# A change to a kernel

A Trainium2 kernel in raw Bass. Each change is traced through the code before it is run; then its result is given, and at the end why.

## The inputs

From the reference program:

~~~python
D_MODEL = 1024
BATCH = 1
SEQ = 256
DEPTH = 1
DEC_BATCH = 1
DEC_SEQ = 512
PAST_LEN = 128
POOL_WINDOWS = (2, 4, 8, 16)
N_POOL_GROUPS = 4
POOL_GROUP_DIM = D_MODEL // 8
POOL_DIM = N_POOL_GROUPS * POOL_GROUP_DIM
N_ATT_HEADS = 8
ATT_HEAD_DIM = D_MODEL // (2 * N_ATT_HEADS)
ATT_V_DIM = 2 * ATT_HEAD_DIM
ATT_DIM = N_ATT_HEADS * ATT_V_DIM
QKV_DIM = 3 * ATT_DIM
IN_DIM = POOL_DIM + QKV_DIM
ROPE_THETA = 10000.0
Q_BLOCK = 128
N_BRANCHES = 2
PEER_HEADS = 8
PEER_KEYS = 128
PEER_EXPERTS = PEER_KEYS * PEER_KEYS
PEER_TOPK = 16
PEER_KEY_DIM = 128
PEER_HALF = PEER_KEY_DIM // 2
TOKEN_CHUNK = 128
NORM_EPS = 1e-6
kernel_name = "hybrid_pool_diffattn_peer_encoder"
_drawn_inputs = setup_inputs
def setup_inputs(seed: int = 0) -> dict:
    key = jax.random.key(seed)
    ks = jax.random.split(key, 32)
    f32 = jnp.float32
    nrm = lambda k, shape, s: jax.random.normal(k, shape, dtype=f32) * s
    L, D = DEPTH, D_MODEL
    return {
        "x_prompt": nrm(ks[0], (BATCH, SEQ, D), 1.0),
        "x_sample": nrm(ks[1], (DEC_BATCH, DEC_SEQ, D), 1.0),
        "c_prompt": nrm(ks[2], (BATCH, D), 1.0),
        "c_sample": nrm(ks[3], (DEC_BATCH, D), 1.0),
        "w_ada": nrm(ks[4], (L, D, 6 * D), D ** -0.5),
        "b_ada": nrm(ks[5], (L, 6 * D), 0.02),
        "g_norm1": 1.0 + nrm(ks[6], (L, D), 0.02),
        "w_in": nrm(ks[7], (L, D, IN_DIM), D ** -0.5),
        "pool_w": nrm(ks[8], (L, N_POOL_GROUPS, POOL_GROUP_DIM, POOL_GROUP_DIM), POOL_GROUP_DIM ** -0.5),
        "pool_scale": 1.0 + nrm(ks[9], (L, POOL_DIM), 0.1),
        "w_pool_out": nrm(ks[10], (L, POOL_DIM, D), POOL_DIM ** -0.5),
        "lam_q1": nrm(ks[11], (L, ATT_HEAD_DIM), 0.1),
        "lam_k1": nrm(ks[12], (L, ATT_HEAD_DIM), 0.1),
        "lam_q2": nrm(ks[13], (L, ATT_HEAD_DIM), 0.1),
        "lam_k2": nrm(ks[14], (L, ATT_HEAD_DIM), 0.1),
        "g_sub": 1.0 + nrm(ks[15], (L, ATT_V_DIM), 0.02),
        "w_att_out": nrm(ks[16], (L, ATT_DIM, D), ATT_DIM ** -0.5),
        "w_gate": nrm(ks[17], (L, D, N_BRANCHES * D), D ** -0.5),
        "b_gate": nrm(ks[18], (L, N_BRANCHES * D), 0.02),
        "w_out": nrm(ks[19], (L, D, D), D ** -0.5),
        "g_norm2": 1.0 + nrm(ks[20], (L, D), 0.02),
        "w_peer_q": nrm(ks[21], (L, D, PEER_HEADS * PEER_KEY_DIM), D ** -0.5),
        "peer_keys": nrm(ks[22], (L, PEER_HEADS, 2, PEER_KEYS, PEER_HALF), PEER_HALF ** -0.5),
        "peer_u": nrm(ks[23], (L, PEER_EXPERTS, D), D ** -0.5),
        "peer_v": nrm(ks[24], (L, PEER_EXPERTS, D), PEER_HEADS ** -0.5),
        "g_final": 1.0 + nrm(ks[25], (D,), 0.02),
    }
def setup_inputs(seed=0):
    import zlib
    import numpy as np
    out = dict(_drawn_inputs(seed))
    spreads = {}
    factors = {'g_norm1': 3.728,
     'lam_k1': 3.525,
     'lam_q2': 3.7,
     'lam_k2': 4.762,
     'g_sub': 15.879,
     'b_gate': 7.79,
     'g_norm2': 9.541,
     'g_final': 7.405}
    for name, (base, spread) in spreads.items():
        noise = np.random.default_rng([zlib.crc32(name.encode()), seed]).standard_normal(out[name].shape)
        drawn = base * np.exp(spread * noise) if base else spread * noise
        out[name] = __import__('jax').numpy.asarray(drawn.astype(out[name].dtype))
    for name, factor in factors.items():
        out[name] = (out[name] * factor).astype(out[name].dtype)
    return out
~~~

## The kernel

This version passes the check below. Parts that the changes do not touch are left out, as marked.

~~~python
from contextlib import ExitStack
import numpy as np
import concourse.bass as bass
from concourse import mybir
F32 = mybir.dt.float32
F32R = mybir.dt.float32r
U32 = mybir.dt.uint32
ALU = mybir.AluOpType
ACT = mybir.ActivationFunctionType
AX = mybir.AxisListType
P = 128
D = 1024
KC = D // P
HEADS = 8
HALF = 64
TOPK = 16
SEQS = (256, 512)
SMAX = max(SEQS)
EPS = 1e-6
LAM_INIT = 0.2
WINDOWS = (2, 4, 8, 16)
PAD = 8
LROW = SMAX + 2 * PAD
STAGE = 64
PHASES = ((0, 1), (2, 3, 4))
GATHERED = 5
WIDTH = tuple(P * len(b) for b in PHASES)
Q_FIRST = (0, 4)
GROUP = (0, 0, 1, 1, 1, 1)
FIRST_STEPS = WIDTH[0] // 4
STEPS = 5 * P // 4
EARLY = 8
LAG = 2
TILE = KC * P
UNIT = 4 * TILE
UNITS_ADA = 12
# ... lines 37 to 43 stand in the diff
C_ID, C_ONE, C_ROT, C_IOTA, C_EDGE, C_N = 0, 128, 256, 384, 512, 512 + 4 * 16
V_G1, V_G2, V_BADA, V_BGATE, V_PSC, V_GSUB, V_LAM, V_N = 0, 8, 16, 64, 80, 84, 85, 85 + 4 * 64
def after(eng, sem, n):
    if isinstance(n, int) and n <= 0:
        return
    eng.wait_ge(sem, n)
def build(nc, consts, params, rope, keys, pool_w, g_final, x_t, weights, c_rows, table, rows_in, outs):
    with ExitStack() as ctx:
        def sb(name, shape, dt=F32):
            return ctx.enter_context(nc.sbuf_tensor(name, shape, dt))
        def sem(name):
            return ctx.enter_context(nc.semaphore(name))
        def scratch(name, *shape):
            return nc.dram_tensor(name, shape, F32, kind="Internal").ap()
        blocks = sum(SEQS) // P
        x1_dram = scratch("x1_scratch", blocks, P, D)
        h2_dram = scratch("h2_scratch", 3, P, KC, 2 * P)
        xg_dram = scratch("xg_scratch", P, D)
        score_dram = scratch("score_scratch", blocks * HEADS, P, 2 * P)
# ... lines 63 to 68 left out
        mod = sb("mod", [P, 48, 2])
# ... lines 70 to 85 left out
        arena = trunk_sb("arena", [P, ARENA])
# ... lines 87 to 99 left out
        hbuf = lay(KC, SMAX)
        obuf = lay(KC, SMAX)
        zbuf = lay(KC, SMAX)
        pbuf = lay(4, LROW)
        ptmp = lay(2, LROW)
        pdif = lay(4, SMAX)
        place_qk = place[0]
        qkraw = lay(2, SMAX)
        rtmp = lay(SMAX)
        vh = lay(2, SMAX)
        expd = lay(2, 2, SMAX)
        amix = lay(2, SMAX)
        sq = lay(2, SMAX)
        rstd = lay(SMAX)
        ovar = zbuf
        cossin = lay(2, SMAX)
        poolw = lay(4, P)
        assert place[0] <= ARENA, place
        place[0] = 0
# ... lines 119 to 124 stand in the diff
        shift_home = [flat3[:, o:o + 2 * TILE].rearrange("p (k n) -> p k n", k=KC) for o in (0, place_qk - 3 * KC * SMAX)]
        sigm = expd.rearrange("p x m (a n) -> p (x m a) n", n=2 * P)
        base_topk = 2 * KC * SMAX
        place[0] = base_topk
        keybd = lay(HEADS, 2 * P)
        qh = lay(2, SMAX)
        place[0] = base_topk + KC * SMAX
        sc = lay(2, 4 * 2 * P)
        x1tok = lay(2, D)
        gt2row = lay(D)
        diag = lay(KC, P)
        xg_row = lay(D)
        trunk_memory.close()
        raw_u, raw_v = sb("raw_u", [P, 4, D]), sb("raw_v", [P, 4, D])
        gate_in = sb("gate_in", [P, 2, WIDTH[1] // STAGE, 2, STAGE])
        u_hi, u_lo = sb("u_hi", [P, 2, KC, P], F32R), sb("u_lo", [P, 2, KC, P], F32R)
        v_hi, v_lo = sb("v_hi", [P, 2, D], F32R), sb("v_lo", [P, 2, D], F32R)
        c_hi, c_lo = sb("c_hi", [P, 2, WIDTH[1]], F32R), sb("c_lo", [P, 2, WIDTH[1]], F32R)
# ... lines 143 to 152 left out
        def whole(t):
            names = "abcd"[:len(t.shape) - 1]
            return t.rearrange("p %s -> p (%s)" % (" ".join(names), " ".join(names)))
        rows = whole(staged[:])[:, 0:4 * 2 * D].rearrange("p (r n) -> p r n", r=4)
        late = whole(staged[:])[:, 4 * 2 * D:4 * 2 * D + 2 * D].rearrange("p (x n) -> p x n", x=2)
        f_gf, f_gt2 = late[:, 0, :], (whole(hot1[:]), late[:, 1, :])
        x_tok, g_acc = whole(hot2[:]), whole(hot2g[:])
        expert = sel_t[:, 0, P:2 * P].bitcast(U32)
        gate_g = sel[:, 2, P:2 * P]
        dot, cf = small[:, 8:12], small[:, 12:16]
        f_ya, f_x1a, f_x1b, f_yb = f_a[:, 0:2, :], f_a[:, 2:4, :], f_a, f_b[:, 0:3, :]
        ps = ctx.enter_context(nc.psum_tensor("ps", [P, 8, 512], F32))
        consts_in = sem("consts_in")
        group_in = sem("group_in")
        phase = sem("phase")
        unit_in = [sem("unit_in0"), sem("unit_in1")]
        c_in, c_sigmoid, ada_in, ada_done = (
            sem("c_in"), sem("c_sigmoid"), [sem("ada_in%d" % i) for i in range(4)], sem("ada_done"))
        lam_dot, lam_exp = sem("lam_dot"), sem("lam_exp")
# ... lines 172 to 177 stand in the diff
        proj = {k: sem(k + "_proj") for k in "qkv"}
        copied = {k: sem(k + "_copied") for k in "qkv"}
        vt_copied, v_turned = sem("vt_copied"), sem("v_turned")
        rotated = {k: sem(k + "_rotated") for k in "qk"}
        roped = {k: sem(k + "_roped") for k in "qk"}
        scored, maxed, expd_ready, mixed, turned, turned_copied = (
            sem("scored"), sem("maxed"), sem("expd_ready"), sem("mixed"), sem("turned"), sem("turned_copied"))
        pv_done, o_copied = sem("pv_done"), sem("o_copied")
        z_done, sig_done, z_ready = sem("z_done"), sem("sig_done"), sem("z_ready")
        out_done, x1_ready, x_again = sem("out_done"), sem("x1_ready"), sem("x_again")
        x1_turned, x1_copied, x1_stored = sem("x1_turned"), sem("x1_copied"), [sem("x1_stored0"), sem("x1_stored1")]
        keys_in, pq_done, pq_copied, keyed, keyed_copied = (
            sem("keys_in"), sem("pq_done"), sem("pq_copied"), sem("keyed"), sem("keyed_copied"))
        scores_stored = [sem("scores_stored0"), sem("scores_stored1")]
        h2_stored = sem("h2_stored")
        o_squared, o_summed, o_var, o_rstd, o_normed = (
            sem("o_squared"), sem("o_summed"), sem("o_var"), sem("o_rstd"), sem("o_normed"))
        diag_ready, gt2_done, gt2_copied, gt2_stored = (
            sem("diag_ready"), sem("gt2_done"), sem("gt2_copied"), sem("gt2_stored"))
# ... lines 197 to 226 left out
        def wtile(u, i):
            o = (u % 2) * UNIT + i * TILE
            return ring[:, o:o + TILE].rearrange("p (k n) -> p k n", k=KC)
        def unit_landed(eng, u):
            eng.wait_ge(unit_in[u % 2], 16 * (u // 2 + 1))
# ... lines 232 to 239 left out
        qbase = [0, HEADS * SEQS[0] // P]
        tbase = [0, SEQS[0] // P]
        @block.sync
        def _(sp):
# ... lines 244 to 246 left out
            def load_unit(u, half):
                sp.dma_start(ring[:, half * UNIT:(half + 1) * UNIT], u).then_inc(unit_in[half], 16)
# ... lines 249 to 252 left out
            for g, S in enumerate(SEQS):
                if g:
                    all_done(sp)
                def constants_of(g):
                    S = SEQS[g]
                    sp.dma_start(cossin[:, :, 0:S], rope[:, :, 0:S]).then_inc(group_in, 16)
                    sp.dma_start(poolw, pool_w).then_inc(group_in, 16)
                if g == 0:
                    sp.dma_start(hbuf[:, :, 0:S], x_t[g]).then_inc(group_in, 16)
# ... lines 262 to 272 left out
                with sp.Fori(1, HEADS // 2) as i:
# ... lines 274 to 284 left out
                sp.wait_ge(z_done, HEADS * (g + 1))
# ... lines 286 to 295 left out
                if g + 1 < len(SEQS):
                    sp.wait_ge(x1_copied, tbase[g] + S // P)
                    sp.dma_start(hbuf[:, :, 0:SEQS[g + 1]], x_t[g + 1]).then_inc(group_in, 16)
# ... lines 299 to 301 left out
                for h in range(HEADS):
                    sp.wait_ge(keyed_copied, 8 * g + h + 1)
                    dst = score_dram.rearrange("(t h) p n -> h p t n", h=HEADS)[h, :, tbase[g]:tbase[g] + S // P, :]
                    sp.dma_start(dst, sc[:, h % 2, 0:2 * S].rearrange("p (t n) -> p t n", n=2 * P)
                                 ).then_inc(scores_stored[h % 2], 16)
                    if g + 1 < len(SEQS) and h % 4 == 3:
                        sp.wait_ge(pq_done, 8 * g + h + 1)
                        load_unit(weights[UNITS_ADA + h // 4], (ubase[g + 1] + h // 4) % 2)
                    if g and h == HEADS // 2:
# ... lines 311 to 417 left out
        def _(pe):
            mm = nc.tensor.matmul
            pe.wait_ge(consts_in, 32)
            for g, S in enumerate(SEQS):
                B = S // P
                b = ubase[g]
                def sum_squares(n0):
                    for c in range(KC):
                        pe.wait_ge(sq_ready, n0 + c + 1)
                        mm(ps[:, 2, 0:S], ones, sq[:, c % 2, 0:S], start=(c == 0),
                           stop=(c == KC - 1)).then_inc(sq_summed, 1)
                def product(bank, w, src, n=KC, normed=False):
                    for k in range(n):
                        if normed:
                            pe.wait_ge(norm_done, KC * g + k + 1)
                        last = mm(ps[:, bank, 0:S], w[:, k, :], src[:, k, 0:S], start=(k == 0), stop=(k == n - 1))
                    return last
                def split_product(bank, tile, k0=0, k1=KC, normed=False):
                    n, j = tile
                    if k0 == 0:
                        pe.wait_ge(w_lo_ready, n + (SPLIT_TILES * g + 1))
                    for k in range(k0, k1):
                        if normed:
                            pe.wait_ge(n_split, KC * g + k + 1)
                        wh, wl = (w[:, j, k * P:(k + 1) * P] for w in (w_hi, w_lo))
                        xh, xl = n_hi[:, k, 0:S], n_lo[:, k, 0:S]
                        for x, (a, c) in enumerate(((wh, xh), (wh, xl), (wl, xh))):
                            last = mm(ps[:, bank, 0:S], a, c, start=k == 0 and x == 0,
# ... lines 446 to 452 stand in the diff
                sum_squares(nsq)
                for c in range(4):
                    n = 4 * g + c
                    if c >= 2:
                        pe.wait_ge(p_copied, n - 1)
                    split_product(c % 2, (c, 1 + c % 2), normed=c == 0).then_inc(p_done, 1)
                    if g and c == 1:
                        all_done(pe)
                pe.wait_ge(p_copied, 4 * g + 4)
                def mix_groups(c):
                    n = 4 * g + c
                    pe.wait_ge(pool_diff, n + 1)
                    if c:
                        pe.wait_ge(mix_copied, n)
                    mm(ps[:, 7, 0:S], poolw[:, c, :], pdif[:, c, 0:S], start=True, stop=True).then_inc(mix_done, 1)
                def sum_head(m):
                    pe.wait_ge(o_squared, m + 1)
                    after(pe, o_var, m)
                    mm(ps[:, 6, 0:S], ones, sq[:, 0, 0:S], start=True, stop=True).then_inc(o_summed, 1)
                def head(h, par_, do_proj, do_att):
# ... lines 473 to 477 left out
                    def scores(j):
                        if j == 0:
                            for x in "qk":
                                after(pe, roped[x], hg)
                        after(pe, expd_ready, q0 + j - two)
                        if two and j and (not isinstance(h, int) or h >= 3):
                            pe.wait_ge(o_var, hg - 2)
                        o = 1 - par_
                        for m in range(2):
                            r = slice(HALF * m, HALF * m + HALF)
                            last = mm(score_bank(j, m), qk[r, o, 0, j * P:(j + 1) * P], qk[r, o, 1, 0:S],
                                      start=True, stop=True)
                        last.then_inc(scored, 1)
                    def turn(j):
                        pe.wait_ge(mixed, q0 + j + 1)
                        if two and j == 0:
                            pe.wait_ge(copied["v"], hg)
                        after(pe, turned_copied, q0 + j)
                        for kb in range(B):
                            last = nc.tensor.transpose(ps[:, 5, kb * P:(kb + 1) * P],
                                                       amix[:, j % 2, kb * P:(kb + 1) * P], ident)
# ... lines 499 to 506 stand in the diff
                        pe.wait_ge(vt_copied, hg)
                        if two:
                            after(pe, turned_copied, q0)
                        else:
                            after(pe, copied["v"], hg - 1)
                        for t in range(B):
                            last = nc.tensor.transpose(ps[:, 7 - 2 * two, t * P:(t + 1) * P], vh[:, 0, t * P:(t + 1) * P], ident)
                        last.then_inc(v_turned, 1)
                    def gate_part(j, m, part):
                        last = split_product(zbanks[j][m], gate_tile(j, m), *part)
                        if part[1] == KC:
                            last.then_inc(gate_done, 1)
                    def rotate(x, i):
                        pe.wait_ge(copied[x], hg + 1)
                        if x == "k":
                            pe.wait_ge(roped["q"], hg + 1)
                        else:
                            after(pe, roped["k"], hg)
                        mm(ps[:, 2, 0:S], rot, qkraw[:, i, 0:S], start=True, stop=True).then_inc(rotated[x], 1)
# ... lines 526 to 529 left out
                    if do_proj:
                        project("q", 0, 0, vt_copied, hg, part=(0, 1 - 0.25 * (1 - two)))
                        if do_att:
                            turn_v()
                    else:
                        turn_v()
                        gate_part(0, 0, (0, 4))
                        pe.wait_ge(copied["v"], 8 * g + HEADS)
# ... lines 538 to 542 left out
                    if do_att:
                        if not two:
                            if not isinstance(h, int) or h >= 2:
# ... lines 546 to 548 left out
                    if do_proj:
                        if not two:
                            project("q", 0, 0, part=(0.75, 1))
                        project("k", 1, 1, o_copied, hg - 1, part=(0, 0.5))
                    if do_att and two:
                        pe.wait_ge(expd_ready, q0 + 2)
                        if not isinstance(h, int) or h >= 2:
                            sum_head(hg - 2)
                    if do_proj:
                        pass
                    else:
                        mix_groups(2)
                        pe.wait_ge(roped["k"], 8 * g + HEADS)
# ... lines 562 to 568 left out
                    if do_proj:
                        rotate("q", 0)
                        project("k", 1, 1, part=(0.5, 1))
                    if do_att and two:
                        turn(1)
                    if do_proj:
                        project("v", 2, 0, copied["q"], hg + 1, part=(0, 1 / B))
# ... lines 576 to 581 left out
                    if do_proj:
                        rotate("k", 1)
                        if B > 2:
                            project("v", 2, 0, part=(1 / B, 3 / B))
                    if do_att and B > 2:
                        turn(3)
                    if do_proj:
                        project("v", 2, 0, part=(1 - 1 / B, 1))
                    if do_att:
                        pe.wait_ge(turned_copied, q0 + B)
                        pe.wait_ge(copied["v"], hg)
                        if do_proj:
                            pe.wait_ge(copied["k"], hg + 1)
                        for kb in range(B):
                            last = mm(ps[:, 1, 0:S], vh[:, 1, kb * P:(kb + 1) * P],
# ... lines 597 to 600 left out
                with pe.Fori(0, HEADS // 2 - 1) as i:
                    head(2 * i + 2, 0, True, True)
                    head(2 * i + 3, 1, True, True)
                head(HEADS, 0, False, True)
                sum_head(8 * g + HEADS - 1)
                def z_product(j, m):
                    return product(zbanks[j][m], wtile(b + 9 + j, m), (obuf, pdif)[m - 2], 4 if m == 3 else KC)
                unit_landed(pe, b + 9)
                z_product(0, 3)
                split_product(zbanks[1][1], gate_tile(1, 1)).then_inc(gate_done, 1)
# ... lines 611 to 616 left out
                with pe.Fori(1, KC // 2) as i:
                    for j in range(2):
                        c = 2 * i + j
                        pe.wait_ge(unit_in[(b + 9 + j) % 2], 16 * i + 16 * ((b + 9 + j) // 2 + 1))
                        pe.wait_ge(z_ready, c + (8 * g - 1))
                        for m in range(2):
                            split_product(zbanks[j][m], gate_tile(c, m)).then_inc(gate_done, 1)
# ... lines 624 to 626 left out
                for c in range(KC):
# ... lines 628 to 632 left out
                    product(c % 2, wtile(u, c % 4), zbuf).then_inc(out_done, 1)
                pe.wait_ge(x1_ready, 8 * g + 8)
                sum_squares(nsq + KC)
                for t in range(B):
                    after(pe, x1_copied, tbase[g] + t)
                    for k in range(KC):
                        last = nc.tensor.transpose(ps[:, 6 + k // 4, (k % 4) * P:(k % 4 + 1) * P],
                                                   hbuf[:, k, t * P:(t + 1) * P], ident)
# ... lines 641 to 643 left out
                for k in range(KC):
                    last = mm(ps[:, 6 + k // 4, (k % 4) * P:(k % 4 + 1) * P], ones, diag[:, k, :],
# ... lines 646 to 648 left out
                def key_scores(h):
# ... lines 650 to 653 left out
                    for t in range(B):
                        bank = 2 + 2 * (h % 2) + t // 2
                        o = (t % 2) * 2 * P
                        last = mm(ps[:, bank, o:o + 2 * P], qh[:, h % 2, t * P:(t + 1) * P], keybd[:, h, :],
                                  start=True, stop=True)
                    last.then_inc(keyed, 1)
                for h in range(HEADS):
# ... lines 661 to 665 left out
                    product(h % 2, wtile(u, h % 4), obuf, normed=h == 0).then_inc(pq_done, 1)
# ... lines 667 to 674 left out
                key_scores(HEADS - 1)
            def products(out, pairs, start, stop):
                for x, (a, b_) in enumerate(pairs):
                    last = mm(out, a, b_, start=start and x == 0, stop=stop and x == len(pairs) - 1,
                              skip_group_check=True)
# ... lines 680 to 702 left out
            def gate_step(s, t, taken):
# ... lines 704 to 710 left out
                for x in range(4):
                    last = mm(ps[:, 2 + j, x * P:(x + 1) * P], hot1[:, j, x, :], hot2g[:, j, x, :],
                              start=True, stop=True)
                last.then_inc(g_done, 1)
            def turn_block(b, bank):
                for x in range(3):
                    last = nc.tensor.transpose(ps[:, bank, x * P:(x + 1) * P],
# ... lines 718 to 760 left out
        def _(act):
            A = nc.scalar.activation
            act.wait_ge(consts_in, 32)
            act.wait_ge(c_in, 16)
            for x in range(2):
                A(sigm[:, 4 * x:4 * x + 4], c_row[:, 4 * x:4 * x + 4], ACT.Sigmoid).then_inc(c_sigmoid, 1)
            act.wait_ge(lam_dot, 1)
            A(small[:, 2:4], small[:, 0:2], ACT.Exp).then_inc(lam_exp, 1)
            for g, S in enumerate(SEQS):
                B = S // P
                nsq = 2 * KC * g
                def squares(n0):
                    for c in range(KC):
                        if c >= 2:
                            act.wait_ge(sq_summed, n0 + c - 1)
                        A(sq[:, c % 2, 0:S], hbuf[:, c, 0:S], ACT.Square).then_inc(sq_ready, 1)
# ... lines 777 to 779 left out
                for c in range(2):
                    act.wait_ge(unit_in[b % 2], 16 * (b // 2 + 1))
                    nc.scalar.copy(w_hi[:, 1 + c, :], ring[:, (b % 2) * UNIT + c * TILE:(b % 2) * UNIT + (c + 1) * TILE]
                                   ).then_inc(w_hi_ready, 1)
                act.wait_ge(var_ready, 2 * g + 1)
                A(rstd[:, 0:S], rstd[:, 0:S], ACT.Sqrt).then_inc(rstd_ready, 1)
                def shift(n, dst, c):
                    act.wait_ge(scaled, KC * (2 * g + n) + c + 1)
                    src = dst if n else hbuf
                    A(dst[:, c, 0:S], src[:, c, 0:S], ACT.Identity, bias=mod[:, 24 * n + c, g:g + 1]
                      ).then_inc(norm_done if n else n_rounded, 1)
                def split_weights(j, u, i, later=0):
                    act.wait_ge(unit_in[u % 2], 16 * later + 16 * (u // 2 + 1))
                    o = (u % 2) * UNIT + i * TILE
                    nc.scalar.copy(w_hi[:, j, :], ring[:, o:o + TILE]).then_inc(w_hi_ready, 1)
                for c in range(KC):
                    shift(0, n_hi, c)
                if g:
                    all_done(act)
                for c in range(4):
                    act.wait_ge(p_done, 4 * g + c + 1)
# ... lines 801 to 808 stand in the diff
                    A(half, half, ACT.Sqrt).then_inc(o_rstd, 1)
                def load_ada(u, half, home, x):
                    src = weights[bass.ds(u, 1), :, half * UNIT // 2:(half + 1) * UNIT // 2]
                    act.dma_start(home, src.rearrange("a p (k n) -> (a p) k n", k=KC)).then_inc(ada_in[x], 16)
                def load_later(c):
                    act.wait_ge(ada_done, 11 + c if c < 2 else 2 * c + 10)
                    load_ada(ADA_FIRST + 4 + c // 2, c % 2, spare[c % 2], c % 2)
                    load_ada(c // 2, c % 2, shift_home[c % 2], 2 + c % 2)
                def head(h, par_, do_proj, do_att):
                    hg = 8 * g + h
                    q0 = qbase[g] + (h - 1) * B
                    two = int(B == 2)
                    def score_bank(j, m):
                        return ps[:, 3 + m + 3 * two * j, 0:S]
                    def expo(j):
                        pe_ = j % 2
                        act.wait_ge(maxed, q0 + j + 1)
                        after(act, mixed, q0 + j - 1)
                        for m in range(2):
                            last = A(expd[:, pe_, m, 0:S], score_bank(j, m), ACT.Exp,
                                     bias=small[:, 4 + 2 * pe_ + m:5 + 2 * pe_ + m], scale=HALF ** -0.5,
                                     accum_out=small[:, 8 + 2 * pe_ + m:9 + 2 * pe_ + m])
                        last.then_inc(expd_ready, 1)
                    def turned_out(j):
                        act.wait_ge(turned, q0 + j + 1)
                        if j == 0:
                            after(act, pv_done, hg - 1)
                        nc.scalar.copy(amix_t[:, 0:B, j * P:(j + 1) * P],
                                       ps[:, 5, 0:S].rearrange("p (b n) -> p b n", n=P)).then_inc(turned_copied, 1)
                    def raw_out(x, i, bank):
                        act.wait_ge(proj[x], hg + 1)
                        if x == "v":
                            after(act, v_turned, hg)
                            nc.scalar.copy(vh[:, 0, 0:S], ps[:, bank, 0:S]).then_inc(vt_copied, 1)
                        else:
                            after(act, roped[x], hg)
                            nc.scalar.copy(qkraw[:, i, 0:S], ps[:, bank, 0:S]).then_inc(copied[x], 1)
                    def mix_out(c):
                        act.wait_ge(mix_done, 4 * g + c + 1)
# ... lines 848 to 854 stand in the diff
                    if not do_proj:
                        split_weights(2, b + 10, 0)
                    elif do_att:
                        split_next(h, par_, 2)
                    if do_att:
                        expo(0)
                        if two:
                            expo(1)
                            if do_proj:
                                raw_out("q", 0, 0)
                        act.wait_ge(v_turned, hg)
                        after(act, pv_done, hg - 1)
                        nc.scalar.copy(vh[:, 1, 0:S], ps[:, 7 - 2 * two, 0:S]).then_inc(copied["v"], 1)
                        if not do_proj:
                            mix_out(0)
                            mix_out(1)
                        if not two:
                            turned_out(0)
                            expo(1)
                    if do_proj:
                        if not (two and do_att):
                            raw_out("q", 0, 0)
                        split_next(h + 1, 1 - par_, 0)
# ... lines 878 to 889 left out
                    if do_proj:
                        raw_out("k", 1, 1)
                        split_next(h + 1, 1 - par_, 1)
                    if do_att and two:
                        turned_out(1)
                    if not do_proj:
                        act.wait_ge(gate_done, 2 * KC * g + 2)
                        split_weights(1, b + 10, 1)
# ... lines 898 to 902 left out
                    if do_proj:
# ... lines 904 to 906 left out
                    if do_att:
                        act.wait_ge(pv_done, hg)
                        after(act, o_summed, hg - 1)
                        A(sq[:, 0, 0:S], ps[:, 1, 0:S], ACT.Square).then_inc(o_squared, 1)
                        hh = h - 1
                        dst = (obuf[:, hh, 0:S] if isinstance(hh, int)
                               else obuf[:, bass.ds(hh, 1), 0:S].rearrange("p a s -> p (a s)"))
# ... lines 914 to 916 left out
                with act.Fori(0, HEADS // 2 - 1) as i:
                    head(2 * i + 2, 0, True, True)
                    head(2 * i + 3, 1, True, True)
                head(HEADS, 0, False, True)
                root_variance(1)
                def gate_weights(c):
                    for m in range(2):
                        act.wait_ge(gate_done, 2 * KC * g + 2 * c + m - 1)
                        split_weights(m, b + 9 + c, m)
                for c in range(KC):
# ... lines 927 to 929 left out
                    for m in range(2):
                        last = A(expd[:, c % 2, m, 0:S], ps[:, zbanks[c % 2][m], 0:S], ACT.Sigmoid,
                                 bias=par[:, V_BGATE + 8 * m + c:V_BGATE + 8 * m + c + 1])
# ... lines 933 to 946 left out
                A(rstd[:, 0:S], rstd[:, 0:S], ACT.Sqrt).then_inc(rstd_ready, 1)
# ... lines 948 to 953 left out
                for h in range(HEADS + 1):
                    if h < HEADS:
# ... lines 956 to 959 left out
                    if g and h == HEADS // 2:
                        act.wait_ge(xg_turned, 1)
                        nc.scalar.copy(xg_row.rearrange("p (a n) -> p a n", a=2), ps[:, 6:8, :]).then_inc(xg_copied, 1)
                    if h:
# ... lines 964 to 967 left out
                        bank = 2 + 2 * (m % 2)
                        nc.scalar.copy(sc[:, m % 2, 0:2 * S].rearrange("p (a n) -> p a n", n=512),
                                       ps[:, bank:bank + S // 256, :]).then_inc(keyed_copied, 1)
# ... lines 971 to 979 left out
            def gelu(n, k, t):
                act.wait_ge(s_done, k + 1)
                after(act, c_lo_ready, k - 1)
                A(coef[:, t % 2, 0:WIDTH[n]], ps[:, t % 2, 0:WIDTH[n]], ACT.Gelu).then_inc(gelu_done, 1)
# ... lines 984 to 991 left out
            def scale_hot(s, col, t, tokens=4):
                act.wait_ge(hot2_ready, s + 1)
                after(act, g_done, s - 1)
                for x in range(tokens):
                    last = A(hot2g[:, t % 2, x, :], hot2[:, t % 2, x, :], ACT.Copy, scale=sel_t[:, 2, bass.ds(col + x, 1)])
# ... lines 997 to 1015 left out
            def exp_block(b0, nb, n):
                act.wait_ge(shifted, n)
                v = sel[:, 2, b0 * P:(b0 + nb) * P]
                A(v, v, ACT.Exp).then_inc(exped, 1)
            def take_block(b, bank, done):
                last = copy(sel_t[:, :, (b % 2) * P:(b % 2 + 1) * P], ps[:, bank, 0:3 * P].rearrange("p (x n) -> p x n", x=3))
                if done:
                    last.then_inc(sel_copied, 1)
            def gathered(j, t):
                act.wait_ge(dotted, j + 1)
                after(act, row_used, j - 3)
                A(dot[:, t:t + 1], dot[:, t:t + 1], ACT.Gelu)
                act.drain()
                A(cf[:, t:t + 1], dot[:, t:t + 1], ACT.Copy, scale=gate_g[:, bass.ds(j, 1)]).then_inc(cf_ready, 1)
# ... lines 1030 to 1054 left out
            def norm_y(part, sums, var):
                if part == 1:
                    act.wait_ge(y_ready, 1)
                    for j in range(2):
                        last = A(f_x1a[:, j, :], f_ya[:, j, :], ACT.Square, accum_out=sums[:, j:j + 1])
                    last.then_inc(y_squared, 1)
                else:
                    act.wait_ge(y_var, 1)
                    A(var, var, ACT.Sqrt).then_inc(y_rstd, 1)
# ... lines 1064 to 1127 left out
            def square_block(x, j):
                act.wait_ge(y_ready, 2 + x)
                A(f_x1b[:, j, :], f_yb[:, j, :] if j < 3 else g_acc, ACT.Square, accum_out=small[:, j:j + 1]
                  ).then_inc(y_squared, 1)
            def root_block(x, j):
                act.wait_ge(y_var, 2 + x)
                A(small[:, 4 + j:5 + j], small[:, 4 + j:5 + j], ACT.Sqrt).then_inc(y_rstd, 1)
# ... lines 1135 to 1143 left out
        def _(dve):
# ... lines 1145 to 1160 left out
            def search(early, s, col, part):
                if part == 0:
# ... lines 1163 to 1165 left out
                if part < 2:
                    top16(score_in[:, part, :], cand[:, part].rearrange("p a b -> p (a b)")[:, 0:P], best[:, part, :], besti[:, part, :])
                    if part == 1:
# ... lines 1169 to 1171 left out
                elif part == 2:
# ... lines 1173 to 1205 left out
            def first_units(u, home):
                for i in range(4):
                    row_sum(mod[:, 4 * u + i, 0:1], home(i), 0, home(i))
            def add_bias(c0, c1, g):
                tt(mod[:, c0:c1, g], mod[:, c0:c1, g], par[:, V_BADA + c0:V_BADA + c1], ALU.add)
            def one_plus(g, n, v):
                dve.drain()
                stt(out=scl[:, g, n, :], in0=mod[:, 24 * n + 8:24 * n + 16, g], scalar=1.0,
                    in1=par[:, v:v + 8], op0=ALU.add, op1=ALU.mult)
            def both_groups(c, x, home, landed, i):
# ... lines 1216 to 1221 left out
                if i == 1:
                    dve.drain()
                    tt(mod[:, bass.ds(c, 2), :], modsum[:], par[:, bass.ds(V_BADA + c, 2)].unsqueeze(2).broadcast_to((P, 2, 2)),
                       ALU.add).then_inc(ada_done, 1)
            def second_group(c, x, landed):
# ... lines 1227 to 1231 left out
                tt(mod[:, bass.ds(c, 2), 1:2], modsum[:, :, 1:2], par[:, bass.ds(V_BADA + c, 2)].unsqueeze(2),
                   ALU.add).then_inc(ada_done, 1)
            def ring_tile(u):
                return lambda i: wtile(u, i).rearrange("p (a x) n -> p a (x n)", a=4)
# ... lines 1236 to 1256 left out
            for g, S in enumerate(SEQS):
# ... lines 1258 to 1263 left out
                def norm(n, dst):
# ... lines 1265 to 1267 left out
                    for d in range(KC + 2 * (1 - n)):
                        if d < KC:
                            stt(out=dst[:, d, 0:S], in0=hbuf[:, d, 0:S], scalar=scl[:, g, n, d:d + 1],
                                in1=rstd[:, 0:S], op0=ALU.mult, op1=ALU.mult).then_inc(scaled, 1)
                        if n == 0 and d >= 2:
                            c = d - 2
                            dve.wait_ge(n_rounded, KC * g + c + 1)
                            stt(out=n_lo[:, c, 0:S], in0=hbuf[:, c, 0:S], scalar=mod[:, c, g:g + 1],
                                in1=n_hi[:, c, 0:S].bitcast(F32), op0=ALU.add, op1=ALU.subtract).then_inc(n_split, 1)
                norm(0, hbuf)
# ... lines 1278 to 1285 left out
                def head(h, par_, do_proj, do_att):
# ... lines 1287 to 1298 left out
                    def mix(j):
                        pe_ = j % 2
                        zs = small[:, 8 + 2 * pe_:10 + 2 * pe_]
                        dve.wait_ge(expd_ready, q0 + j + 1)
                        after(dve, turned, q0 + j - 1)
                        V.reciprocal(zs, zs)
                        dve.drain()
                        ts(expd[:, pe_, 1, 0:S], expd[:, pe_, 1, 0:S], zs[:, 1:2], nlam[:, 0:1], ALU.mult, ALU.mult)
                        dve.drain()
                        stt(out=amix[:, pe_, 0:S], in0=expd[:, pe_, 0, 0:S], scalar=zs[:, 0:1],
                            in1=expd[:, pe_, 1, 0:S], op0=ALU.mult, op1=ALU.add).then_inc(mixed, 1)
                    def rope_(x, i):
                        dst = qk[:, par_, i, 0:S]
                        dve.wait_ge(copied[x], hg + 1)
                        after(dve, scored, q0)
                        tt(dst, qkraw[:, i, 0:S], cossin[:, 0, 0:S], ALU.mult)
                        dve.wait_ge(rotated[x], hg + 1)
                        tt(rtmp[:, 0:S], ps[:, 2, 0:S], cossin[:, 1, 0:S], ALU.mult)
                        dve.drain()
                        tt(dst, dst, rtmp[:, 0:S], ALU.add).then_inc(roped[x], 1)
                    def later_unit(i):
# ... lines 1320 to 1329 stand in the diff
                    if do_att:
                        maxima(0)
                        if two:
                            maxima(1)
                        mix(0)
                        if not two:
                            maxima(1)
                        mix(1)
                    lower(h, par_, 2)
                    if do_att:
                        if B > 2:
                            maxima(2)
                    if do_proj:
                        rope_("q", 0)
                    if do_att and two and (not isinstance(h, int) or h >= 2):
                        head_variance(h - 2)
                    lower(h + 1, 1 - par_, 0)
                    if do_att and B > 2:
                        mix(2)
                        maxima(3)
                    if do_proj:
# ... lines 1351 to 1353 left out
                    lower(h + 1, 1 - par_, 1)
                    if do_att and not two:
                        mix(3)
                        if not isinstance(h, int) or h >= 2:
# ... lines 1358 to 1360 left out
                with dve.Fori(0, HEADS // 2 - 1) as i:
                    head(2 * i + 2, 0, True, True)
                    head(2 * i + 3, 1, True, True)
                head(HEADS, 0, False, True)
                for h in range(HEADS):
                    if h == HEADS // 2:
                        head_variance(HEADS - 1)
                    if h % (HEADS // 2) == 0:
                        dve.wait_ge(o_rstd, 2 * g + h // (HEADS // 2) + 1)
# ... lines 1370 to 1384 left out
                with dve.Fori(0, KC // 2 - 1) as i:
                    for j in range(2):
# ... lines 1387 to 1389 left out
                        if g:
                            for x in range(1 + j):
                                for part in range(4):
                                    search(True, 3 * i + (j + x), 48 * i + 16 * (j + x), part)
# ... lines 1394 to 1396 left out
                if g:
                    for part in range(4):
                        search(True, Z_SEARCHES - 1, 16 * (Z_SEARCHES - 1), part)
# ... lines 1400 to 1407 left out
                for c in range(KC):
                    dve.wait_ge(out_done, 8 * g + c + 1)
                    stt(out=hbuf[:, c, 0:S], in0=ps[:, c % 2, 0:S], scalar=mod[:, 16 + c, g:g + 1],
                        in1=obuf[:, c, 0:S], op0=ALU.mult, op1=ALU.add).then_inc(x1_ready, 1)
                for k in range(KC):
                    last = ts(diag[:, k, :], ident, mod[:, 40 + k, g:g + 1], None, ALU.mult)
# ... lines 1414 to 1416 left out
                if g:
                    with dve.Fori(Z_SEARCHES, 16) as i:
                        for part in range(4):
                            search(True, i, 16 * i, part)
# ... lines 1421 to 1469 left out
            def shift_block(b0, nb):
                h = nb * HEADS
# ... lines 1472 to 1475 left out
            def norm_block(b0, nb, n):
                h = nb * HEADS
# ... lines 1478 to 1512 left out
            def norm_y(part):
                sums, var = small[:, 0:2], small[:, 4:6]
                if part == 0:
# ... lines 1516 to 1521 left out
                elif part == 1:
                    dve.drain()
                    tt(f_ya, f_ya, f_x1a, ALU.add).then_inc(y_ready, 1)
                elif part == 2:
# ... lines 1526 to 1533 left out
            def body(n, i, stage=0, building=False, search_col=None, first=False, last=False, prep=None):
                for t in range(4):
# ... lines 1536 to 1564 left out
                    elif first:
                        for part in (0, 1) if t % 2 == 0 else (2, 3):
                            search(False, t // 2, 16 * (t // 2), part)
# ... lines 1568 to 1631 left out
        def _(pool):
            G = nc.gpsimd
            for g, S in enumerate(SEQS):
                L = S + 2 * PAD
                def lower(n, j, u, i):
                    pool.wait_ge(w_hi_ready, n + (SPLIT_TILES * g + 1))
                    o = (u % 2) * UNIT + i * TILE
                    G.tensor_tensor(w_lo[:, j, :], ring[:, o:o + TILE], w_hi[:, j, :].bitcast(F32), ALU.subtract
                                    ).then_inc(w_lo_ready, 1)
# ... lines 1641 to 1659 left out
                def head_weights(h, par_):
                    for i in range(3):
                        lower(3 * h + (4 + i), i, b + 1 + par_, i)
                b = ubase[g]
                for c in range(4):
                    lower(c, 1 + c % 2, b, c)
                    if c == 1:
                        if g:
                            all_done(pool)
                        G.memset(pbuf[:, :, 0:PAD], 0.0)
                        G.memset(pbuf[:, :, PAD + S:L], 0.0)
                for h in range(4):
                    if g:
                        head_weights(h, h % 2)
                    elif h == 0:
                        for i in range(2):
                            lower(4 + i, i, b + 1, i)
                    window(h, WINDOWS[h])
                if g:
                    with pool.Fori(2, HEADS // 2) as i:
                        for j in range(2):
                            head_weights(2 * i + j, j)
                if g:
# ... lines 1683 to 1689 stand in the diff
            with pool.Fori(Z_SEARCHES, 16) as i:
                load_scores(pool, True, i)
            all_done(pool)
            def lower_v(k, t):
                pool.wait_ge(v_hi_ready, k + 1)
                G.tensor_tensor(v_lo[:, t % 2, :], raw_v[:, t, :], v_hi[:, t % 2, :].bitcast(F32), ALU.subtract
                                ).then_inc(v_lo_ready, 1)
            def gather(j):
                after(pool, row_used, j - 3)
                G.indirect_dma_start(rows[:, j % 4, :], None, rows_in,
                                     bass.IndirectOffsetOnAxis(ap=expert[:, j:j + 1], axis=0)
                                     ).then_inc(row_in[j % 4], 16)
            with pool.Fori(0, 31) as i:
                for t in range(4):
                    lower_v(4 * i + t, t)
            lower_v(P - 4, 0)
            lower_v(P - 3, 1)
            pool.wait_ge(expert_ready, 1)
            pool.wait_ge(gates_stored[0], 80)
# ... lines 1709 to 1733 left out
def kernel(**inputs):
# ... lines 1735 to 1749 left out
    for h in range(HEADS):
# ... lines 1751 to 1766 left out
    keys = np.zeros((P, HEADS, 2 * P), f)
# ... lines 1768 to 1784 left out
    outs = [nc.dram_tensor("out_%d" % g, (1, S, D), F32, kind="ExternalOutput").ap() for g, S in enumerate(SEQS)]
# ... lines 1786 to 1789 left out
~~~

## The check

Each version is built for the chip and then run in the instruction-level simulator with its race detector on. The run must end, and the outputs must be finite and agree with the reference within bounds. A version can fail by a data race, a semaphore race, a deadlock, NaN or inf, wrong values, a read of memory that it has not written, or a refusal by the build. The simulator fills memory that was never written with NaN and refuses most reads of bytes that still belong to an earlier tile. The race detector takes semaphore waits and drains, with what follows from them, as order. Queue order serves between TensorE's matmuls and transposes, except in the row-tile case below; on another engine it does not order a compute instruction's write after an earlier compute instruction's read, whatever the distance. It also counts as data races, when nothing orders them, two engines on one PSUM bank and 32-partition quadrant, reads included; two matmuls from different row tiles of one tiling mode into one bank and quadrant; and two Pool instructions in which different Q7 cores both read or both write the same 16 partitions, the cores being counted from each operand's start partition. A wait on an engine's compute instruction covers its earlier compute instructions. Most reads of SBUF or PSUM bytes last written under another tensor's name are refused, padding included.

## Change 1, to the kernel above

~~~diff
--- before.py
+++ after.py
@@ -37,7 +37,9 @@
 ADA_FIRST = 4
 ADA_RING = 2
 UNITS_GROUP = 21
-SPLIT_TILES = 4 + 3 * HEADS + 2 * KC
+PLAIN = (2,)
+SPLIT_HEAD = (2, 3)
+SPLIT_TILES = 4 + SPLIT_HEAD[0] * HEADS + 2 * KC
 Z_SEARCHES = 3 * (KC // 2 - 1) + 1
 ARENA = 26240
 NEG = -3.0e38
@@ -119,6 +121,7 @@
         qk = lay(2, 2, SMAX)
         amix_t = lay(4, SMAX)
         spare = (ovar[:, :, SEQS[0]:SEQS[0] + 2 * P], obuf[:, :, SEQS[0]:SEQS[0] + 2 * P])
+        n_plain = [x[:, j, SEQS[0]:2 * SEQS[0]] for x in (qkraw, vh, amix, sq) for j in range(2)]
         c_row = hbuf[:, :, SEQS[0]:SEQS[0] + 2 * P]
         ada_dump = pdif[:, :, SEQS[0]:SEQS[0] + 2 * P]
         flat3 = arena[:, 3 * KC * SMAX:]
@@ -172,6 +175,7 @@
         sq_ready, sq_summed, var_ready, rstd_ready, norm_done = (
             sem("sq_ready"), sem("sq_summed"), sem("var_ready"), sem("rstd_ready"), sem("norm_done"))
         scaled, n_rounded, n_split = sem("scaled"), sem("n_rounded"), sem("n_split")
+        n_shifted = sem("n_shifted")
         w_hi_ready, w_lo_ready, gate_done = sem("w_hi_ready"), sem("w_lo_ready"), sem("gate_done")
         p_done, p_copied, pool_diff = sem("p_done"), sem("p_copied"), sem("pool_diff")
         mix_done, mix_copied = sem("mix_done"), sem("mix_copied")
@@ -446,7 +450,7 @@
                                       stop=k == KC - 1 and x == 2, skip_group_check=True)
                     return last
                 def gate_tile(c, m):
-                    return 4 + 3 * HEADS + 2 * c + m, 2 if isinstance(c, int) and (c, m) == (1, 0) else m
+                    return 4 + SPLIT_HEAD[g] * HEADS + 2 * c + m, 2 if isinstance(c, int) and (c, m) == (1, 0) else m
                 nsq = 2 * KC * g
                 pe.wait_ge(group_in, 48 * (g + 1))
                 after(pe, keyed_copied, 8 * g)
@@ -499,8 +503,18 @@
                         last.then_inc(turned, 1)
                     def project(x, i, bank, free_sem=None, free_n=0, part=(0, 1)):
                         after(pe, free_sem, free_n)
-                        n, j = 3 * h + (4 + i), i
-                        last = split_product(bank, (n, j), int(part[0] * KC), int(part[1] * KC))
+                        k0, k1 = int(part[0] * KC), int(part[1] * KC)
+                        if g == 0 and i in PLAIN:
+                            if k0 == 0:
+                                u = b + 1 + par_
+                                pe.wait_ge(unit_in[u % 2], 16 * ((h - par_) // 2) + 16 * (u // 2 + 1))
+                                if isinstance(h, int) and h == 0:
+                                    pe.wait_ge(n_shifted, KC)
+                            for k in range(k0, k1):
+                                last = mm(ps[:, bank, 0:S], wtile(b + 1 + par_, i)[:, k, :], n_plain[k],
+                                          start=k == 0, stop=k == KC - 1, skip_group_check=True)
+                        else:
+                            last = split_product(bank, (SPLIT_HEAD[g] * h + (4 + i), i), k0, k1)
                         if part[1] == 1:
                             last.then_inc(proj[x], 1)
                     def turn_v():
@@ -801,8 +815,12 @@
                     nc.scalar.copy(pbuf[:, c, PAD:PAD + S], ps[:, c % 2, 0:S]).then_inc(p_copied, 1)
                     if c < 2:
                         split_weights(1 + c, b, c + 2)
-                    if c:
+                    if c and not (g == 0 and c - 1 in PLAIN):
                         split_weights(c - 1, b + 1, c - 1)
+                if g == 0:
+                    for c in range(KC):
+                        act.wait_ge(n_split, c + 1)
+                        A(n_plain[c], hbuf[:, c, 0:S], ACT.Identity, bias=mod[:, c, 0:1]).then_inc(n_shifted, 1)
                 def root_variance(x):
                     half = ovar[:, x * HEADS // 2:(x + 1) * HEADS // 2, 0:S]
                     act.wait_ge(o_var, 8 * g + (x + 1) * HEADS // 2)
@@ -848,7 +866,8 @@
                         A(pdif[:, c, 0:S], ps[:, 7, 0:S], ACT.Copy,
                           scale=par[:, V_PSC + c:V_PSC + c + 1]).then_inc(mix_copied, 1)
                     def split_next(h, par_, i):
-                        split_weights(i, b + 1 + par_, i, later=(h - par_) // 2)
+                        if not (g == 0 and i in PLAIN):
+                            split_weights(i, b + 1 + par_, i, later=(h - par_) // 2)
                     if do_proj and g == 0:
                         act.wait_ge(ada_done, h + 3)
                         load_ada(ADA_FIRST + (h - par_) // 2, par_, spare[par_], par_)
@@ -1320,10 +1339,10 @@
                         if g == 0 and do_proj:
                             both_groups(2 * h + 4 * ADA_FIRST, par_, spare[par_], 8 * h + (32 - 8 * par_), i)
                     def lower(hh, p_, i):
-                        if g == 0 and do_proj:
-                            if i == 2 and isinstance(h, int) and h == 0:
+                        if g == 0 and do_proj and i not in PLAIN:
+                            if i == 0 and isinstance(h, int) and h == 0:
                                 dve.wait_ge(w_lo_ready, 6)
-                            dve.wait_ge(w_hi_ready, 3 * hh + (5 + i))
+                            dve.wait_ge(w_hi_ready, SPLIT_HEAD[0] * hh + (5 + i))
                             o = ((ubase[0] + 1 + p_) % 2) * UNIT + i * TILE
                             tt(w_lo[:, i, :], ring[:, o:o + TILE], w_hi[:, i, :].bitcast(F32), ALU.subtract
                                ).then_inc(w_lo_ready, 1)
@@ -1683,7 +1702,7 @@
                     load_scores(pool, True, 0)
                 for c in range(1 - g, KC):
                     for m in range(2):
-                        lower(4 + 3 * HEADS + 2 * c + m, 2 if (c, m) == (1, 0) else m, b + 9 + c, m)
+                        lower(4 + SPLIT_HEAD[g] * HEADS + 2 * c + m, 2 if (c, m) == (1, 0) else m, b + 9 + c, m)
                     if g and c >= 2:
                         for x in range(1 + c % 2):
                             load_scores(pool, True, 3 * (c // 2 - 1) + 1 + c % 2 + x)
~~~

### Trace

1. Hunks in order.
- Constants: `PLAIN = (2,)`, `SPLIT_HEAD = (2, 3)`, `SPLIT_TILES` falls from 44 to 36.
- `n_plain`: eight [128, 256] views, columns 256:512 of `qkraw`, `vh`, `amix`, `sq`.
- New semaphore `n_shifted`.
- PE `gate_tile`: offset per group.
- PE `project`: in group 0, tile 2 (v) is multiplied straight from the ring, bank 0, fp32.
- ACT: skips the split of head 0's tile 2 and adds eight Identity writes to `n_plain`.
- ACT `split_next`: skips i = 2 in group 0.
- DVE `lower`: skips i = 2; the guard `w_lo_ready, 6` moves to i = 0.
- Pool: gate index per group.

2. Do the `n_plain` bytes belong to something live? Arena offsets: hbuf, obuf and zbuf end at 12288, pbuf at 14400, ptmp at 15424, pdif at 17472 (= `place_qk`), qkraw at 18496, rtmp at 19008, vh at 20032, expd at 22080, amix at 23104, sq at 24128, rstd at 24640. In group 0, S = 256, and the printed uses of qkraw, vh, amix and sq stop at `0:S`. The views therefore lie in unused columns. `spare`, `ada_dump` and `c_row` are columns of zbuf, obuf, pdif and hbuf, which are disjoint from them. The arena does not grow.

3. `shift_home[1]` spans 17472 to 19520, which covers qkraw and `vh[:, 0]`, hence four of the views (qkraw both, `vh[:, 0]`; three full views in fact, since vh row 1 starts at 19520). When is it filled? `load_later` waits for `ada_done` of 11 or more, while head h's own load waits h + 3, at most 10 at head 7. The calls are not printed, but the count places them behind head 7's loads; if they follow ACT's copy of head 7's v, that copy's `act.wait_ge(proj[x], hg + 1)` covers PE's last read. The call site itself is left out.

4. Who writes `n_plain` before PE reads it? ACT: `act.wait_ge(n_split, c + 1)`, then Identity of `hbuf[:, c, 0:S]` with `mod[:, c, 0:1]`. `norm(0, hbuf)` scaled hbuf in place, and the same sum with the same bias gave `n_hi`, so the value is right. `n_split` c + 1 follows `scaled` for that column. PE waits `n_shifted, KC` at h == 0, an int in the first call, and later heads follow in TensorE order. The count reaches exactly 8.

5. The new read of hbuf comes later than the old ones, and `qk` (0 to 2048) and `amix_t` (2048 to 4096) lie on hbuf. Does anything overwrite it first? DVE's first `rope_` waits `copied["q"]` of 1, an ACT instruction after the eight Identities, and a wait covers earlier ones. ACT's own `amix_t` copy waits `turned`, which follows `mixed`, which follows `expd_ready` from ACT itself. That loop through other engines orders the write after the read, not merely queue position.

6. Operands: stationary `wtile(b + 1 + par_, i)[:, k, :]` is [128, 128] fp32, moving is [128, 256] fp32, output is 256 columns of bank 0. `product` already multiplies ring tiles this way. `start=k == 0` falls in the first part only: for B = 2 the parts are (0, 0.5) and (0.5, 1), k 0 to 3 then 4 to 7. The middle part is guarded by `B > 2`. Legal, and one accumulation group. Bank 0 is free by `copied["q"], hg + 1` as before.

7. Counting `w_hi_ready` in group 0: two at the start, then c = 0 gives tile 2, c = 1 tiles 3 and 4, c = 2 tile 5, c = 3 nothing: 6. Heads 0 to 7 each add two through `split_next(h + 1, ...)`: 22. Head 8 adds tiles 22 and 23: 24. Gates c = 2 to 7 add 12: 36 = `SPLIT_TILES`. PE asks for tile 2h + 4 + i: head 0 has 4, 5; head 4 has 12, 13; head 7 has 18, 19. Head 8 in `split_next` is 20, 21, equal to `gate_tile(0, m)` = 4 + 16 + m. Agreement.

8. `w_lo_ready`: Pool 4 + 2 = 6; DVE heads 1 to 8, two each, 22; Pool c = 1 to 7, 14: 36. DVE's first lower is now `lower(1, 1, 0)`: it waits `w_lo_ready` 6 and `w_hi_ready` 2 + 5 = 7, tile 6. The moved guard still puts Pool's increments ahead of DVE's. For i = 1 it waits 8, and head 8 gives 21 and 22. No wait exceeds what its producer gives.

9. Slots without the third split. Slot 0 is rewritten after `raw_out("q")`, slot 1 after `raw_out("k")`. Slot 2 is next written for gate (1, 0) in head 8; its last reader was pool tile 3, and ACT waited `p_done` 4. Pool's w_lo slot 2 follows through `w_hi_ready` 23. Safe.

10. Are Pool's increments for tile 22 ordered after DVE's for 20 and 21? No printed line shows it: Pool's `lower` waits `w_hi_ready`, and ACT's head 8 split waits only for unit b + 10. Nothing removed by the diff visibly carried it, since the dropped `lower(h, par_, 2)` stood before those two in DVE order. Open.

11. The ring itself: PE now reads tile 2 until `proj["v"]`. Who holds SP's reload back? The loop `with sp.Fori(1, HEADS // 2)` is left out and unchanged. If it waits for `proj["v"]`, the read is covered, and the `unit_in` wait on PE (same formula as ACT's `later`) cannot be overtaken. If it counts `w_lo_ready` at three per head, loads for later heads would never be issued: head 4's wait would need a 13th increment that itself needs head 4's unit. The printed loads for other stages wait on consumption (`z_done`, `pq_done`).

12. Does the removed `w_lo_ready` wait before v protect anything else? Bank 2 is guarded by `roped["q"]`, the score banks by `expd_ready` and `o_var`, bank 5 by `turned_copied` and `copied["v"]`, bank 1 by `o_copied` and `copied["k"]`. None leaned on it. ACT's added waits on `n_split` depend only on ACT's earlier `n_rounded`, so no cycle arises.

13. Weighing: the printed counts, slots, addresses and values all agree, and v gains precision. The riskiest access is PE's read of the ring tile against SP's reload, whose closing line is not printed; the next is `n_plain`, closed by `pe.wait_ge(n_shifted, KC)`. The forecast is a pass, with a hang or ring race from the hidden SP wait as the main alternative.

Verdict before the run: it passes the check (chance of passing: 75 in 100).

### Result

The version passed the check. It also gave the right result on a Trainium2 chip.

## Why change 1 passed

A near version failed with a data race:

~~~text
RaceCondition: Single-core race (core 0)
READ(arena) without proper synchronization with prior op WRITE(arena) which is DVE instruction #59, but this READ is only synchronized with DVE instructions through #57.
Prior Instruction I-9102 : DVE TensorTensor wait:S[q_copied]>=1 out=[dt.float32@arena_set:[[26240, 128], [1, 256]]] in=[dt.float32@arena_set+17504:[[26240, 128], [1, 256]], dt.float32@arena_set+24672:[[26240, 128], [1, 256]]] op=AluOpType.mult 
[cut]
~~~

From that version to this one:

~~~diff
--- before.py
+++ after.py
@@ -122,4 +122,5 @@
         amix_t = lay(4, SMAX)
         spare = (ovar[:, :, SEQS[0]:SEQS[0] + 2 * P], obuf[:, :, SEQS[0]:SEQS[0] + 2 * P])
+        n_plain = [x[:, j, SEQS[0]:2 * SEQS[0]] for x in (qkraw, vh, amix, sq) for j in range(2)]
         c_row = hbuf[:, :, SEQS[0]:SEQS[0] + 2 * P]
         ada_dump = pdif[:, :, SEQS[0]:SEQS[0] + 2 * P]
@@ -511,5 +512,5 @@
                                     pe.wait_ge(n_shifted, KC)
                             for k in range(k0, k1):
-                                last = mm(ps[:, bank, 0:S], wtile(b + 1 + par_, i)[:, k, :], hbuf[:, k, 0:S],
+                                last = mm(ps[:, bank, 0:S], wtile(b + 1 + par_, i)[:, k, :], n_plain[k],
                                           start=k == 0, stop=k == KC - 1, skip_group_check=True)
                         else:
@@ -820,5 +821,5 @@
                     for c in range(KC):
                         act.wait_ge(n_split, c + 1)
-                        A(hbuf[:, c, 0:S], hbuf[:, c, 0:S], ACT.Identity, bias=mod[:, c, 0:1]).then_inc(n_shifted, 1)
+                        A(n_plain[c], hbuf[:, c, 0:S], ACT.Identity, bias=mod[:, c, 0:1]).then_inc(n_shifted, 1)
                 def root_variance(x):
                     half = ovar[:, x * HEADS // 2:(x + 1) * HEADS // 2, 0:S]
~~~

The easiest thing to break was the lifetime of v's moving operand. `qk = lay(2, 2, SMAX)` and `amix_t` lie on `hbuf`, and head 0's `rope_("q", 0)` writes there, yet `project("v", ...)` needs all eight normalised columns in every head of group 0.

The near version shifted `hbuf` in place and multiplied from `hbuf[:, k, 0:S]`. Its message shows DVE TensorTensor I-9102, waiting on `q_copied`, writing [128, 256] at arena offset 0. That is both `qk[:, 0, 0, 0:S]` and `hbuf[:, 0, 0:S]`. The cut message does not name the reader. Likely it is the k = 0 matmul of v's first part: that part waits `copied["q"]`, which precedes the rope, and stands before `rotate("k", 1)`, where PE waits `roped["q"]`. A wait alone would leave PE reading roped q in place of the input (not run).

The passing version writes to and reads from `n_plain = [x[:, j, SEQS[0]:2 * SEQS[0]] ...]`: columns 256 to 511 of `qkraw`, `vh`, `amix` and `sq`, which group 0's printed `0:S` uses leave alone. `pe.wait_ge(n_shifted, KC)` orders the first reads after ACT's writes.

The deciding rule comes from the check and the message: a read needs an ordered path from the previous write to its bytes.

The trace in hindsight. The forecast was right. Step 2's free columns with step 5's overlap decide it, though the trace never says that PE's v reads outlive `hbuf`.

Step 2 is false at "ptmp at 15424": 14400 + 2 × 528 is 15456, so each later offset is 32 short; `qkraw` starts at 17504, as the message prints.

Step 3 is false at "17472 to 19520" (17504 to 19552), "vh row 1 starts at 19520" (19552) and "four of the views" (three).

The counts 36, 7, 21 and 22 recompute. Steps 3, 11 and part of 7 rested on left-out lines, and step 10 stayed open; the pass settles step 11's ring reload for the simulator. Step 13 names `n_shifted` as the closing line, but that orders only the writes before the reads; the columns prevent the overwrite.

To carry over. When a change makes a later stage read an earlier stage's buffer, list every tensor laid over those bytes and find the first write there; if reads continue past it, check that the copy sits in columns which nothing writes until the last read.
